# A change to a kernel

A Trainium2 kernel in Tile. Each change is traced through the code before it is run; then its result is given, and at the end why.

## The inputs

From the reference program:

~~~python
D_MODEL = 1024
BATCH = 1
SEQ = 256
DEPTH = 2
PLE_DIM = 256
N_EVEN = (DEPTH + 1) // 2
N_ODD = DEPTH // 2
DA_HEADS = 4
DA_HEAD_DIM = 64
DA_V_DIM = 2 * DA_HEAD_DIM
DA_QK_WIDTH = DA_HEADS * 2 * DA_HEAD_DIM
DA_WIDTH = DA_HEADS * DA_V_DIM
ROPE_THETA = 500000.0
ROT_DIM = DA_HEAD_DIM // 4
Q_BLOCK = 128
SC_WIDTH = 512
SC_WIDTH_CONV = 3
EVEN_IN_WIDTH = 3 * DA_QK_WIDTH // 2 * 2 // 2 * 0 + DA_QK_WIDTH * 2 + DA_WIDTH + 3 * SC_WIDTH
GM_WIDTH = D_MODEL
GM_GROUPS = 8
GM_GROUP_CH = GM_WIDTH // GM_GROUPS
GM_CHUNK = 128
D_FF = 2816
N_EXPERTS = 8
TOP_K = 2
MOE_BLOCK = 256
RMS_EPS = 1e-6
LN_EPS = 1e-5
kernel_name = "hybrid_diffattn_shortconv_gmlp_moe_ple"
_drawn_inputs = setup_inputs
def setup_inputs(seed: int = 0) -> dict:
    key = jax.random.key(seed)
    ks = list(jax.random.split(key, 40))
    cnt = [0]
    def nk():
        cnt[0] += 1
        return ks[cnt[0] - 1]
    def nrm(shape, scale):
        return scale * jax.random.normal(nk(), shape, jnp.float32)
    def gain(shape):
        return 1.0 + nrm(shape, 0.05)
    x = nrm((BATCH, SEQ, D_MODEL), 1.0)
    p = nrm((DEPTH, BATCH, SEQ, PLE_DIM), 1.0)
    positions = (jax.random.randint(nk(), (BATCH, 1), 0, 1024, jnp.int32)
                 + jnp.arange(SEQ, dtype=jnp.int32)[None, :])
    dsc = D_MODEL ** -0.5
    return {
        "x": x,
        "p": p,
        "positions": positions,
        "ln_mix": gain((DEPTH, D_MODEL)),
        "ln_ffn": gain((DEPTH, D_MODEL)),
        "ln_ple": gain((DEPTH, D_MODEL)),
        "a_w_in": nrm((N_EVEN, D_MODEL, EVEN_IN_WIDTH), dsc),
        "a_lambda": nrm((N_EVEN, 4, DA_HEAD_DIM), 0.1),
        "a_subln": gain((N_EVEN, DA_V_DIM)),
        "a_conv_w": nrm((N_EVEN, SC_WIDTH, SC_WIDTH_CONV), SC_WIDTH_CONV ** -0.5),
        "a_w_out": nrm((N_EVEN, DA_WIDTH + SC_WIDTH, D_MODEL), (DA_WIDTH + SC_WIDTH) ** -0.5),
        "ffn_w1": nrm((N_EVEN, D_MODEL, D_FF), dsc),
        "ffn_w3": nrm((N_EVEN, D_MODEL, D_FF), dsc),
        "ffn_w2": nrm((N_EVEN, D_FF, D_MODEL), D_FF ** -0.5),
        "c_w_in": nrm((N_ODD, D_MODEL, 2 * GM_WIDTH), dsc),
        "c_ln_g": gain((N_ODD, GM_WIDTH)),
        "c_ln_b": nrm((N_ODD, GM_WIDTH), 0.02),
        "c_w_s": nrm((N_ODD, GM_GROUPS, GM_CHUNK, GM_CHUNK), GM_CHUNK ** -0.5),
        "c_b_s": 1.0 + nrm((N_ODD, GM_GROUPS, GM_CHUNK), 0.1),
        "c_w_out": nrm((N_ODD, GM_WIDTH, D_MODEL), GM_WIDTH ** -0.5),
        "router_w": nrm((N_ODD, D_MODEL, N_EXPERTS), dsc),
        "moe_w1": nrm((N_ODD, N_EXPERTS, D_MODEL, D_FF), dsc),
        "moe_w3": nrm((N_ODD, N_EXPERTS, D_MODEL, D_FF), dsc),
        "moe_w2": nrm((N_ODD, N_EXPERTS, D_FF, D_MODEL), D_FF ** -0.5),
        "ple_gate": nrm((DEPTH, D_MODEL, D_MODEL), dsc),
        "ple_proj": nrm((DEPTH, PLE_DIM, D_MODEL), PLE_DIM ** -0.5),
        "final_norm": gain((D_MODEL,)),
    }
def setup_inputs(seed=0):
    import zlib
    import numpy as np
    out = dict(_drawn_inputs(seed))
    spreads = {}
    factors = {'ln_ple': 3.459, 'c_ln_b': 4.948, 'c_ln_g': 3.056}
    for name, (base, spread) in spreads.items():
        noise = np.random.default_rng([zlib.crc32(name.encode()), seed]).standard_normal(out[name].shape)
        drawn = base * np.exp(spread * noise) if base else spread * noise
        out[name] = jnp.asarray(drawn.astype(out[name].dtype))
    for name, factor in factors.items():
        out[name] = (out[name] * factor).astype(out[name].dtype)
    return out
~~~

## The kernel

This version passes the check below. Parts that the changes do not touch are left out, as marked.

~~~python
import math
from contextlib import ExitStack
import numpy as np
import concourse.bass as bass
import concourse.tile as tile
from concourse import mybir
# ... lines 7 to 12 stand in the diff
ALU = mybir.AluOpType
AX = mybir.AxisListType
PSUM = bass.MemoryType.PSUM
P = 128
D = 1024
F = 2816
NE = 8
CAP = 128
SLICES = [384] * 6 + [256] * 2
SOFF = [sum(SLICES[:i]) for i in range(len(SLICES))]
# ... lines 23 to 40 stand in the diff
        off = 0
        for n in lens:
            self.chunks.append((i, off, n))
            off += n
    def rows(self, units):
        total = sum(u[3] for u in units)
        room = total % RAWC or RAWC
        i = 0
        while i < len(units):
            j, n = i, 0
            while j < len(units) and n < room:
                n += units[j][3]
                j += 1
            assert n == room
            parts, off, a = [], 0, i
            while a < j:
                b = a + 1
                while b < j and units[b][0] is units[a][0] and units[b][2:] == units[a][2:] \
                        and units[b][1] == units[b - 1][1] + 1:
                    b += 1
                w, k, c0, n1 = units[a]
                src = w[k * P:(k + b - a) * P, c0:c0 + n1].rearrange("(k p) f -> p k f", p=P)
                parts.append((off, n1, b - a, src))
                off += n1 * (b - a)
                a = b
            r = room % CVC or CVC
            self.add(parts, [r] + [CVC] * ((room - r) // CVC))
            i, room = j, RAWC
    def slab(self, w, s):
# ... lines 70 to 91 stand in the diff
        self.n_conv += 1
        if self.n_conv == len(self.chunks) or self.chunks[self.n_conv][0] != ti:
            self.loaded.pop(0)
# ... lines 95 to 101 stand in the diff
        hi, lo, m = self.cur
        o = self.pos
        self.pos += n
        assert self.pos <= m
        return hi[:, o:o + n], lo[:, o:o + n]
@with_exitstack
def decoder_trunk(ctx: ExitStack, tc: tile.TileContext, x, p, positions, ln_mix, ln_ffn, ln_ple, a_w_in,
                  a_lambda, a_subln, a_conv_w, a_w_out, ffn_w1, ffn_w3, ffn_w2, c_w_in, c_ln_g, c_ln_b,
                  c_w_s, c_b_s, c_w_out, router_w, moe_w1, moe_w3, moe_w2, ple_gate, ple_proj, final_norm,
                  out, stop=None):
# ... lines 112 to 125 stand in the diff
            ring = fixed[name]
# ... lines 127 to 151 stand in the diff
    pp1, pg1 = ple_proj[1], ple_gate[1]
    st.rows([(pp0, k, 0, 1024) for k in range(2)])
    for s in range(NSL):
        st.slab(ffn_w1[0], s)
        st.slab(ffn_w3[0], s)
    w2f = ffn_w2[0]
    st.rows([(w2f, k, 0, 1024) for k in range(22)])
    st.rows([(pg0, k, 0, 1024) for k in range(8)])
    for c in (1024, 0):
        st.rows([(ci, k, c, 1024) for k in range(8)])
    st.rows([(co, k, 0, 1024) for k in range(8)])
    def w2rows(w, s):
        return [(w, SOFF[s] // P + j, 0, 1024) for j in range(SLICES[s] // P)]
    steps = [(e, s) for e in range(NE) for s in range(NSL)]
# ... lines 166 to 184 stand in the diff
    nc.sync.dma_start(lam_in, bcast(a_lambda, 256))
    subl = cst.tile([P, 1], F32, name="subl")
    nc.sync.dma_start(subl, a_subln.rearrange("o p -> p o"))
    cw = cst.tile([P, 4, 3], F32, name="cw")
    nc.sync.dma_start(cw, a_conv_w[0].rearrange("(j p) w -> p j w", p=P))
    rw = cst.tile([P, 8, NE], F32, name="rw")
    nc.sync.dma_start(rw, router_w[0].rearrange("(k p) e -> p k e", p=P))
    st.prefetch()
    jp = cst.tile([P, P], F32, name="jp")
    G.iota(jp, pattern=[[1, P]], base=0, channel_multiplier=-1, allow_small_or_imprecise_dtypes=True)
    iota = cst.tile([P, P], F32, name="iota")
    G.iota(iota, pattern=[[1, P]], base=0, channel_multiplier=0, allow_small_or_imprecise_dtypes=True)
    ident = cst.tile([P, P], F32, name="ident")
# ... lines 198 to 221 stand in the diff
        def lo(self, k, tb=None):
# ... lines 223 to 232 stand in the diff
            for j in range(4):
                c = (q * 4 + j) * P
                T.transpose(b[:, j * P:(j + 1) * P], src[:, c:c + P], ident)
            bv = b.rearrange("p (a c) -> p a c", a=4)
            hi = tr.h[q][:, :, tb * P:(tb + 1) * P]
            S.activation(hi, bv, AF.Copy)
            V.tensor_sub(tr.l[q][:, :, tb * P:(tb + 1) * P], bv, hi.bitcast(F32))
    def norm_T(g, name, keep=False):
        tr, kept = Tr(name), []
        for tb in range(2):
            hn = t4(name="hn")
# ... lines 244 to 247 left out
    def mm3(o, ah, al, bh, bl, first, last, **kw):
        T.matmul(o, ah, bh, start=first, stop=False, **kw)
        T.matmul(o, ah, bl, start=False, stop=False, **kw)
        T.matmul(o, al, bh, start=False, stop=last, **kw)
    def lin_tok(tr, ks, banks, first=0, last=0, done=None, hook=None):
        todo = [(i, k, hf) for i, k in enumerate(ks) for hf in range(2)]
# ... lines 254 to 256 left out
        for gi, grp in enumerate(groups):
            ws = [st.take(512) for _ in grp]
# ... lines 259 to 281 left out
        for tb in range(2):
# ... lines 283 to 290 left out
    kk = cst.tile([P, 2, 8], F32, name="kk")
    MAGIC = 12582912.0
    V.tensor_scalar(kk, ang, 1.0 / (2 * math.pi), MAGIC, op0=ALU.mult, op1=ALU.add)
    V.tensor_scalar(kk, kk, MAGIC, None, op0=ALU.subtract)
# ... lines 295 to 297 left out
    for c in (c1, c2, c3):
        V.scalar_tensor_tensor(ang, kk, -c, ang, op0=ALU.mult, op1=ALU.add)
    V.tensor_scalar(ang, ang, 3.1415925, -3.1415925, op0=ALU.min, op1=ALU.max)
    sin = cst.tile([P, 2, 8], F32, name="sin")
    cos = cst.tile([P, 2, 8], F32, name="cos")
    S.activation(sin, ang, AF.Sin)
    S.activation(cos, ang, AF.Sin, scale=0.5)
    V.tensor_mul(cos, cos, cos)
    V.tensor_scalar(cos, cos, -2.0, 1.0, op0=ALU.mult, op1=ALU.add)
    lam = cst.tile([P, 1], F32, name="lam")
    ls = cst.tile([P, 2], F32, name="ls")
    junk = t4(name="junk")
    for i in range(2):
        V.scalar_tensor_tensor(junk[:, :64], lam_in[:, i * 128:i * 128 + 64], 1.0,
                               lam_in[:, i * 128 + 64:i * 128 + 128], op0=ALU.mult, op1=ALU.mult,
# ... lines 313 to 331 stand in the diff
            cb = cos[:, tb:tb + 1, :].to_broadcast([P, 16, 8])
            sb = sin[:, tb:tb + 1, :].to_broadcast([P, 16, 8])
            r = t4((P, 4, 16, 8), name="rope")
            t1, t2 = t[:, :, 0:8], t[:, :, 8:16]
# ... lines 336 to 341 left out
            yield
            for hf, dst in ((0, qT), (1, kT)):
                b = bank("qkT")
                for j in range(4):
                    c = hf * 512 + j * P
# ... lines 347 to 403 stand in the diff
        bv = b.rearrange("p (a c) -> p a c", a=4)
        hi = cat.h[0][:, :, qb * P:(qb + 1) * P]
# ... lines 406 to 440 stand in the diff
            V.tensor_scalar(cv[:, j], cg[:, j], cw[:, j, 2:3], None, op0=ALU.mult)
            V.scalar_tensor_tensor(cv[:, j, 1:], cg[:, j, :255], cw[:, j, 1:2], cv[:, j, 1:],
                                   op0=ALU.mult, op1=ALU.add)
            V.scalar_tensor_tensor(cv[:, j, 2:], cg[:, j, :254], cw[:, j, 0:1], cv[:, j, 2:],
                                   op0=ALU.mult, op1=ALU.add)
    def conv_out(i, b):
# ... lines 447 to 474 stand in the diff
            for j in range(2):
                T.transpose(b[:, j * 256 + tb * P:j * 256 + (tb + 1) * P], pt[:, tb, j * P:(j + 1) * P], ident)
        bv = b.rearrange("p (a c) -> p a c", a=2)
        S.activation(pT[0], bv, AF.Copy)
        V.tensor_sub(pT[1], bv, pT[0].bitcast(F32))
        bk = [[bank("pp") for _ in range(2)] for _ in range(2)]
        for k in range(2):
            for hf in range(2):
                wh, wl = st.take(512)
# ... lines 484 to 497 stand in the diff
                sl = slice(hf * 512, (hf + 1) * 512)
                S.activation(gt[:, sl], bk[tb][hf], AF.Sigmoid)
                V.tensor_mul(gt[:, sl], gt[:, sl], pps[tb][:, sl])
                V.tensor_add(h[:, tb, sl], h[:, tb, sl], gt[:, sl])
        lin_tok(hT, range(8), bk, 4, 6, done)
# ... lines 503 to 512 stand in the diff
        for bks in (ab, b3):
            for k in range(8):
                wh, wl = st.take(SLICES[s])
                feat_piece(hT, k, wh, wl, nb, bks, 0, k == 0, k == 7)
        gt = t4((P, 4, 256), name="sil")
        for i in range(len(ab)):
            n = min(2, nb - 2 * i)
            f0 = SOFF[s] // P + 2 * i
            sl = gt[:, 2 * i:2 * i + n].rearrange("p a c -> p (a c)")
            S.activation(sl, ab[i][:, :n * 256], AF.Silu)
            V.tensor_mul(sl, b3[i][:, :n * 256], sl)
            for j in range(n):
# ... lines 525 to 531 stand in the diff
    ple(g_ple0, pps)
# ... lines 533 to 567 stand in the diff
        vn.append(t)
    lin_tok(hT, range(8), bk, 4, 6, vdone)
    ub = [bank("up") for _ in range(4)]
    for k in range(8):
# ... lines 572 to 578 stand in the diff
    for i in range(4):
        b = bank("sgp")
        for j in range(2):
            gi = 2 * i + j
            for tb in range(2):
                T.matmul(b[:, j * 256 + tb * P:j * 256 + (tb + 1) * P], vn[tb][:, gi * P:(gi + 1) * P],
                         wsT[:, gi], start=j == 0 and tb == 0, stop=True, skip_group_check=True)
        tmp = t4((P, 2, 2, P), name="sgt")
        V.tensor_add(tmp, b.rearrange("p (a t c) -> p a t c", a=2, t=2),
                     bs[:, 2 * i:2 * i + 2][:, :, None, :].to_broadcast([P, 2, 2, P]))
        tv = tmp.rearrange("p a t c -> p a (t c)")
        V.tensor_mul(tv, tv, uT[i // 2][:, (i % 2) * 2:(i % 2) * 2 + 2])
        hi = sg.h[i // 2][:, (i % 2) * 2:(i % 2) * 2 + 2]
# ... lines 592 to 601 stand in the diff
    rank = cst.tile([P, 2, NE], F32, name="rank")
    for tb in range(2):
        t = t4(name="hnk")
        rms(tb, g_ffn1, t)
        hn.append(t)
        tT = t4((P, 8, P), name="hnT")
        for q in range(2):
            b = bank("tp")
            for j in range(4):
                c = (q * 4 + j) * P
                T.transpose(b[:, j * P:(j + 1) * P], t[:, c:c + P], ident)
            S.activation(tT[:, q * 4:q * 4 + 4].rearrange("p a c -> p (a c)"), b, AF.Copy)
        b = bank("lg")
        for k in range(8):
            T.matmul(b[:, :NE], tT[:, k], rw[:, k], start=k == 0, stop=k == 7)
        lg = sm(NE, name="lg")
        V.tensor_copy(lg, b[:, :NE])
        m8 = sm(NE, name="m8")
        V.max(m8, lg)
        i8 = sm(NE, U32, name="i8")
# ... lines 622 to 632 left out
        V.tensor_scalar(g0[:, 0:1], df, 1.0, None, op0=ALU.add)
        V.reciprocal(g0[:, 0:1], g0[:, 0:1])
        V.tensor_mul(g0[:, 1:2], df, g0[:, 0:1])
        V.tensor_scalar(Gt[:, tb], oh[:, :NE], g0[:, 0:1], None, op0=ALU.mult)
        V.scalar_tensor_tensor(Gt[:, tb], oh[:, NE:], g0[:, 1:2], Gt[:, tb], op0=ALU.mult, op1=ALU.add)
    b = bank("rk")
    T.matmul(b[:, 0:NE], before, A[:, 0], start=True, stop=True, skip_group_check=True)
    T.matmul(b[:, NE:2 * NE], before, A[:, 1], start=False, stop=False, skip_group_check=True)
    T.matmul(b[:, NE:2 * NE], ones, A[:, 0], start=False, stop=True, skip_group_check=True)
    T.matmul(b[:, 2 * NE:3 * NE], ones, A[:, 0], start=False, stop=False, skip_group_check=True)
    T.matmul(b[:, 2 * NE:3 * NE], ones, A[:, 1], start=False, stop=True, skip_group_check=True)
    V.tensor_scalar(rank, A, -1e4, 1e4, op0=ALU.mult, op1=ALU.add)
    V.tensor_add(rank.rearrange("p t e -> p (t e)"), b[:, 0:2 * NE], rank.rearrange("p t e -> p (t e)"))
    cnt = cst.tile([P, NE + 1], F32, name="cnt")
    V.tensor_copy(cnt[:, :NE], b[:, 2 * NE:3 * NE])
    V.reduce_max(cnt[:, NE:NE + 1], cnt[:, :NE], axis=AX.X)
    cnt_i = cst.tile([P, NE + 1], I32, name="cnt_i")
    V.tensor_copy(cnt_i, cnt)
    rank2 = cst.tile([P, 2, NE], F32, name="rank2")
    V.tensor_scalar(rank2, rank, -float(CAP), None, op0=ALU.add)
    def prep(e, rk):
# ... lines 654 to 660 stand in the diff
                k = q * 4 + j
                for tb in range(2):
                    T.matmul(b[:, j * P:(j + 1) * P], hn[tb][:, k * P:(k + 1) * P], so[:, tb],
                             start=j == 0 and tb == 0, stop=tb == 1, skip_group_check=True)
            hi = xh[:, q * 4:q * 4 + 4].rearrange("p a c -> p (a c)")
            S.activation(hi, b, AF.Copy)
            V.tensor_sub(xl[:, q * 4:q * 4 + 4].rearrange("p a c -> p (a c)"), b, hi.bitcast(F32))
        b = bank("gp")
        for tb in range(2):
            T.transpose(b[:, tb * P:(tb + 1) * P], so[:, tb], ident)
        for tb in range(2):
            T.matmul(b[:, 256:257], so[:, tb], Gt[:, tb, e:e + 1], start=False, stop=tb == 1,
                     skip_group_check=True)
        gs = ohp.tile([P, 256], F32R, tag="gs", name="gs")
        S.activation(gs, b[:, :256], AF.Copy)
        gg = ohp.tile([P, 1], F32, tag="gg", name="gg")
        V.tensor_copy(gg, b[:, 256:257])
        return dict(xh=xh, xl=xl, gs=gs, gg=gg, y=None)
    def up(c, s, stream):
# ... lines 680 to 691 stand in the diff
    def turn(g, s):
        n = SLICES[s]
# ... lines 694 to 700 stand in the diff
    def down(c, s, t, stream):
        if c["y"] is None:
            c["y"] = [bank("y") for _ in range(2)]
        nb = SLICES[s] // P
        for j in range(nb):
            for hf in range(2):
                wh, wl = stream.take(512)
# ... lines 708 to 714 stand in the diff
            V.scalar_tensor_tensor(c["yl"][:, sl], c["y"][hf], c["gg"], c["yh"][:, sl].bitcast(F32),
                                   op0=ALU.mult, op1=ALU.subtract)
    def combine(c):
        for tb in range(2):
            for hf in range(2):
                sl = slice(hf * 512, (hf + 1) * 512)
                b = bank("cb")
# ... lines 722 to 728 stand in the diff
            g = up(ctxs[e], s, stream)
            if done is not None:
                combine(done)
                done = None
            if prev is not None:
                pe, ps, pt = prev
                down(ctxs[pe], ps, pt, stream)
                if ps == NSL - 1:
# ... lines 737 to 754 stand in the diff
    with tc.If(cmax > CAP):
# ... lines 756 to 762 stand in the diff
                experts(es, rank2, st2)
# ... lines 764 to 773 stand in the diff
        'a_w_out', 'ffn_w1', 'ffn_w3', 'ffn_w2', 'c_w_in', 'c_ln_g', 'c_ln_b', 'c_w_s', 'c_b_s', 'c_w_out',
        'router_w', 'moe_w1', 'moe_w3', 'moe_w2', 'ple_gate', 'ple_proj', 'final_norm']
_OUTS = [((1, 256, 1024), 'float32')]
def kernel(**inputs):
    import concourse.bacc as _bacc
    from concourse.bass_utils import run_bass_kernel_spmd as _run
    nc = _bacc.Bacc("TRN2", target_bir_lowering=False, num_devices=1)
    arrays, args = {}, []
    for name in _INS:
        a = np.ascontiguousarray(inputs[name])
        arrays[f"in_{name}_dram"] = a
        args.append(nc.dram_tensor(f"in_{name}_dram", a.shape, mybir.dt.from_np(a.dtype),
                                   kind="ExternalInput").ap())
    for i, (shape, dtype) in enumerate(_OUTS):
        args.append(nc.dram_tensor(f"out_{i}_dram", shape, mybir.dt.from_np(np.dtype(dtype)),
# ... lines 789 to 793 left out
~~~

## The check

Each version is built for the chip and then run in the instruction-level simulator with its race detector on. The run must end, and the outputs must be finite and agree with the reference within bounds. A version can fail by a data race, a semaphore race, a deadlock, NaN or inf, wrong values, a read of memory that it has not written, or a refusal by the build. The simulator fills memory that was never written with NaN and refuses most reads of bytes that still belong to an earlier tile. Tile gives a tile its slot at its first write; tiles of one tag take their slots in the order in which the code first writes them, while other ready work may be reordered; a deadlock over slots is found when the kernel is built. The race detector takes semaphore waits and drains, with what follows from them, as order. Queue order serves between TensorE's matmuls and transposes, except in the row-tile case below; on another engine it does not order a compute instruction's write after an earlier compute instruction's read, whatever the distance. It also counts as data races, when nothing orders them, two engines on one PSUM bank and 32-partition quadrant, reads included; two matmuls from different row tiles of one tiling mode into one bank and quadrant; and two Pool instructions in which different Q7 cores both read or both write the same 16 partitions, the cores being counted from each operand's start partition. A wait on an engine's compute instruction covers its earlier compute instructions. Most reads of SBUF or PSUM bytes last written under another tensor's name are refused, padding included.

## Change 1, to the kernel above

~~~diff
--- before.py
+++ after.py
@@ -7,6 +7,7 @@
 from concourse._compat import with_exitstack
 F32 = mybir.dt.float32
 F32R = mybir.dt.float32r
+BF = mybir.dt.bfloat16
 I32 = mybir.dt.int32
 U32 = mybir.dt.uint32
 AF = mybir.ActivationFunctionType
@@ -23,18 +24,15 @@
 NSL = len(SLICES)
 RAWC = 3072
 CVC = 1536
-MANUAL = False
-RAWB = 6
-CVB = 3
-T4B = 20
+RAWA, RAWB = 5, 3
+CVA, CVB = 3, 1
 class Stream:
-    def __init__(self, nc, raw_pool, cv_pool, depth, ring=None):
-        self.ring = ring
-        self.nc, self.rp, self.cp, self.depth = nc, raw_pool, cv_pool, depth
+    def __init__(self, nc, raws, cvs, ring=None):
+        self.nc, self.raws, self.cvs, self.ring = nc, raws, cvs, ring
         self.specs, self.loaded, self.n_load = [], [], 0
         self.chunks, self.ready, self.n_conv = [], [], 0
         self.cur, self.pos, self.n_use = None, 0, 0
-        self.limit = None
+        self.limit, self.base, self.n_spare = None, 0, 0
     def add(self, parts, lens):
         i = len(self.specs)
         self.specs.append(parts)
@@ -70,22 +68,34 @@
         n = SLICES[s]
         src = w[:, SOFF[s]:SOFF[s] + n].rearrange("(k p) f -> p k f", p=P)
         self.add([(0, n, 8, src)], [4 * n, 4 * n])
-    def prefetch(self):
-        while self.n_load < len(self.specs) and len(self.loaded) < self.depth:
+    def prefetch(self, most=99):
+        depth = sum(n for _, n in self.raws) if not self.ring else len(self.ring)
+        while self.n_load < len(self.specs) and len(self.loaded) < min(depth, most):
             if self.ring:
-                t = self.ring[self.n_load % len(self.ring)]
+                t = self.ring[self.n_load % depth]
             else:
-                t = self.rp.tile([P, RAWC], F32, tag="raw", name="raw")
+                q = (self.n_load - self.base) % depth
+                pool = self.raws[0][0] if q < self.raws[0][1] else self.raws[1][0]
+                t = pool.tile([P, RAWC], F32, tag="raw", name="raw")
             for off, w, m, src in self.specs[self.n_load]:
                 self.nc.sync.dma_start(t[:, off:off + w * m].rearrange("p (k f) -> p k f", k=m), src)
             self.loaded.append((self.n_load, t))
             self.n_load += 1
+    def spare(self):
+        n = len(self.loaded) + self.n_spare
+        depth = sum(n for _, n in self.raws)
+        q = (self.n_load + self.n_spare - self.base) % depth
+        assert n < depth and self.n_load == len(self.specs)
+        self.n_spare += 1
+        return (self.raws[0][0] if q < self.raws[0][1] else self.raws[1][0]).tile([P, RAWC], F32, tag="raw",
+                                                                                 name="raw")
     def _convert(self):
         ti, off, n = self.chunks[self.n_conv]
         idx, raw = self.loaded[0]
         assert idx == ti
-        hi = self.cp.tile([P, CVC], F32R, tag="whi", name="whi")
-        lo = self.cp.tile([P, CVC], F32R, tag="wlo", name="wlo")
+        cp = self.cvs[self.n_conv % len(self.cvs)]
+        hi = cp.tile([P, CVC], F32R, tag="whi", name="whi")
+        lo = cp.tile([P, CVC], F32R, tag="wlo", name="wlo")
         self.nc.scalar.activation(hi[:, :n], raw[:, off:off + n], AF.Copy)
         self.nc.vector.tensor_sub(lo[:, :n], raw[:, off:off + n], hi[:, :n].bitcast(F32))
         self.ready.append((hi, lo, n))
@@ -95,7 +105,7 @@
             self.prefetch()
     def take(self, n):
         if self.cur is None or self.pos == self.cur[2]:
-            while self.n_conv < min(self.limit or len(self.chunks), self.n_use + CVB):
+            while self.n_conv < min(self.limit or len(self.chunks), self.n_use + len(self.cvs)):
                 self._convert()
             self.cur, self.pos = self.ready.pop(0), 0
             self.n_use += 1
@@ -112,14 +122,16 @@
     nc = tc.nc
     V, S, T, G = nc.vector, nc.scalar, nc.tensor, nc.gpsimd
     cst = ctx.enter_context(tc.tile_pool(name="cst", bufs=1))
-    rawp = ctx.enter_context(tc.tile_pool(name="rawp", bufs=RAWB))
-    cvp = ctx.enter_context(tc.tile_pool(name="cvp", bufs=CVB))
-    t4p = ctx.enter_context(tc.tile_pool(name="t4p", bufs=T4B))
     smp = ctx.enter_context(tc.tile_pool(name="smp", bufs=4))
     ohp = ctx.enter_context(tc.tile_pool(name="ohp", bufs=2))
-    psp = ctx.enter_context(tc.tile_pool(name="psp", bufs=8, space=PSUM))
-    if MANUAL:
-        ctx.enter_context(tc.manual_schedule())
+    psp = ctx.enter_context(tc.tile_pool(name="psp", bufs=4, space=PSUM))
+    rawp = ctx.enter_context(tc.tile_pool(name="rawp", bufs=RAWA))
+    cvp = ctx.enter_context(tc.tile_pool(name="cvp", bufs=CVA))
+    t4p = ctx.enter_context(tc.tile_pool(name="t4p", bufs=6))
+    scope = ExitStack()
+    ctx.enter_context(scope)
+    cvp2 = scope.enter_context(tc.tile_pool(name="cvp2", bufs=CVB))
+    big = [scope.enter_context(tc.tile_pool(name="t4b", bufs=14))]
     fixed = {}
     def t4(shape=(P, 1024), dt=F32, name="t4"):
         if name in fixed:
@@ -127,25 +139,30 @@
             ring.append(ring.pop(0))
             return ring[-1]
         return t4p.tile(list(shape), dt, tag="t4", name=name)
-    def bank(name="bank"):
-        return psp.tile([P, 512], F32, tag="bank", name=name)
+    def tb4(shape=(P, 1024), dt=F32, name="tb4"):
+        if name in fixed:
+            return t4(shape, dt, name)
+        return big[0].tile(list(shape), dt, tag="tb4", name=name)
+    def bank(name="bank", g="B"):
+        return psp.tile([P, 512], F32, tag="bank" + g, name=name)
     def sm(n=1, dt=F32, name="s"):
         return smp.tile([P, n], dt, tag=f"s{n}{dt}", name=name)
     def bcast(src, n, off=0):
         return bass.AP(tensor=src.tensor, offset=src.offset + off, ap=[[0, P], [1, n]])
     h = cst.tile([P, 2, D], F32, name="h")
     xs = x[0].rearrange("(t p) d -> p t d", p=P)
-    for tb in range(2):
-        nc.sync.dma_start(h[:, tb], xs[:, tb])
-    def gain(src, i):
+    def gain(src, i, eng=nc.gpsimd):
         t = t4(name="gain")
-        nc.sync.dma_start(t, bcast(src, D, i * D))
+        eng.dma_start(t, bcast(src, D, i * D))
         return t
-    g_mix0 = gain(ln_mix, 0)
-    st = Stream(nc, rawp, cvp, RAWB)
+    nc.sync.dma_start(h[:, 0], xs[:, 0])
+    g_mix0 = gain(ln_mix, 0, nc.sync)
+    nc.sync.dma_start(h[:, 1], xs[:, 1])
+    st = Stream(nc, [(rawp, RAWA)], [cvp] * CVA + [cvp2] * CVB)
     wi = a_w_in[0]
     CQK, CV, CB, CC, CH = 0, 1024, 1536, 2048, 2560
-    st.rows([(wi, k, CQK, 1024) for k in range(8)] + [(wi, k, c, 512) for c in (CV, CC, CH, CB) for k in range(8)])
+    st.rows([(wi, 0, CQK, 1024)])
+    st.rows([(wi, k, CQK, 1024) for k in range(1, 8)] + [(wi, k, c, 512) for c in (CV, CC, CH, CB) for k in range(8)])
     wo = a_w_out[0]
     st.rows([(wo, k, 0, 1024) for k in (4, 5, 6, 7, 0, 1, 2, 3)])
     pp0, pg0, ci, co = ple_proj[0], ple_gate[0], c_w_in[0], c_w_out[0]
@@ -166,19 +183,23 @@
     m1 = [moe_w1[0, e] for e in range(NE)]
     m3 = [moe_w3[0, e] for e in range(NE)]
     m2 = [moe_w2[0, e] for e in range(NE)]
-    def add_steps(stream, steps):
+    def add_steps(stream, steps, extra=None):
         prev = None
         for e, s in steps:
             stream.slab(m1[e], s)
             stream.slab(m3[e], s)
             if prev is not None:
                 stream.rows(w2rows(m2[prev[0]], prev[1]))
+            if extra and (e, s) == extra[0]:
+                stream.rows(extra[1])
             prev = (e, s)
         stream.rows(w2rows(m2[prev[0]], prev[1]))
-    add_steps(st, steps)
+    moe_tile, moe_chunk = len(st.specs), len(st.chunks)
+    at_pp1 = (NE - 1, 3)
+    add_steps(st, steps, (at_pp1, [(pp1, k, 0, 1024) for k in range(2)]))
     st.limit = len(st.chunks)
-    st.rows([(pp1, k, 0, 1024) for k in range(2)])
     st.rows([(pg1, k, 0, 1024) for k in range(8)])
+    st.prefetch(2)
     pos_i = cst.tile([P, 2], I32, name="pos_i")
     nc.sync.dma_start(pos_i, positions.rearrange("o (t p) -> p (o t)", p=P))
     lam_in = cst.tile([P, 256], F32, name="lam_in")
@@ -198,24 +219,26 @@
     V.tensor_scalar(ident, jp, 0.0, None, op0=ALU.is_equal)
     before = cst.tile([P, P], F32, name="before")
     V.tensor_scalar(before, jp, 0.0, None, op0=ALU.is_gt)
-    maskneg = cst.tile([P, P], F32, name="maskneg")
-    V.tensor_scalar(maskneg, jp, 0.0, -1e30, op0=ALU.is_gt, op1=ALU.mult)
+    identb = cst.tile([P, P], BF, name="identb")
+    V.tensor_scalar(identb, jp, 0.0, None, op0=ALU.is_equal)
+    maskb = cst.tile([P, P], BF, name="maskb")
+    V.tensor_scalar(maskb, jp, 0.0, -1e30, op0=ALU.is_gt, op1=ALU.mult)
     ones = cst.tile([P, P], F32, name="ones")
     V.memset(ones, 1.0)
     mhalf = cst.tile([P, 4], F32, name="mhalf")
     V.memset(mhalf, -0.5)
-    def rstd_of(ss, n, eps, m=1):
+    def rstd_of(ms, eps, m=1):
         v = sm(m, name="var")
-        V.tensor_scalar(v, ss, 1.0 / n, eps, op0=ALU.mult, op1=ALU.add)
+        G.tensor_scalar(v, ms, eps, None, op0=ALU.add)
         r = sm(m, name="rstd")
         G.tensor_tensor(r, v, mhalf[:, :m], op=ALU.pow)
         return r
-    def split_t4(shape, name):
-        return t4(shape, F32R, name + "h"), t4(shape, F32R, name + "l")
     class Tr:
-        def __init__(self, name, nb=8):
-            self.h = [t4((P, 4, 256), F32R, name + "h") for _ in range((nb + 3) // 4)]
-            self.l = [t4((P, 4, 256), F32R, name + "l") for _ in range((nb + 3) // 4)]
+        def __init__(self, name, nb=8, small=0):
+            nt = (nb + 3) // 4
+            al = [tb4] * (nt - small) + [t4] * small
+            self.h = [f((P, 4, 256), F32R, name + "h") for f in al]
+            self.l = [f((P, 4, 256), F32R, name + "l") for f in al]
         def hi(self, k, tb=None):
             a = self.h[k // 4][:, k % 4]
             return a if tb is None else a[:, tb * P:(tb + 1) * P]
@@ -223,10 +246,12 @@
             a = self.l[k // 4][:, k % 4]
             return a if tb is None else a[:, tb * P:(tb + 1) * P]
     def rms(tb, g, dst):
-        ss = sm(name="ss")
-        S.activation(dst, h[:, tb], AF.Square, accum_out=ss)
-        r = rstd_of(ss, D, 1e-6)
-        V.scalar_tensor_tensor(dst, h[:, tb], r, g, op0=ALU.mult, op1=ALU.mult)
+        ms = sm(name="ms")
+        S.activation(dst, h[:, tb], AF.Square, scale=D ** -0.5, accum_out=ms)
+        r = rstd_of(ms, 1e-6)
+        for hf in range(2):
+            sl = slice(hf * 512, (hf + 1) * 512)
+            V.scalar_tensor_tensor(dst[:, sl], h[:, tb, sl], r, g[:, sl], op0=ALU.mult, op1=ALU.mult)
     def transpose_split(tr, src, tb, nblk=8):
         for q in range(nblk // 4):
             b = bank("tp")
@@ -313,19 +338,20 @@
                                accum_out=ls[:, i:i + 1])
     S.activation(ls, ls, AF.Exp)
     V.tensor_sub(lam, ls[:, 0:1], ls[:, 1:2])
+    nlam = cst.tile([P, 1], F32, name="nlam")
     lam_init = 0.8 - 0.6 * math.exp(0.0)
-    V.tensor_scalar(lam, lam, lam_init, None, op0=ALU.add)
+    V.tensor_scalar(nlam, lam, lam_init, -1.0, op0=ALU.add, op1=ALU.mult)
     V.tensor_scalar(subl, subl, 1.0 - lam_init, None, op0=ALU.mult)
     cat = Tr("cat")
-    qk = [t4(name="qk") for _ in range(2)]
-    vv = t4((P, 2, 512), name="v")
-    bk = [[bank("qkp") for _ in range(2)] for _ in range(2)]
+    qk = [tb4(name="qk") for _ in range(2)]
+    vv = tb4((P, 2, 512), name="v")
+    bk = [[bank("qkp", "A") for _ in range(2)] for _ in range(2)]
     lin_tok(hT, range(8), bk, 4, 6)
     for tb in range(2):
         for hf in range(2):
-            S.activation(qk[tb][:, hf * 512:(hf + 1) * 512], bk[tb][hf], AF.Copy)
-    qT = t4((P, 4, 256), name="qT")
-    kT = t4((P, 4, 256), name="kT")
+            S.activation(qk[tb][:, hf * 512:(hf + 1) * 512], bk[tb][hf], AF.Copy, scale=0.125 if hf == 0 else 1.0)
+    qT = tb4((P, 4, 256), name="qT")
+    kT = tb4((P, 4, 256), name="kT")
     def attn_pre():
         for tb in range(2):
             t = qk[tb].rearrange("p (g d) -> p g d", d=64)
@@ -347,57 +373,51 @@
                     T.transpose(b[:, j * P:(j + 1) * P], qk[tb][:, c:c + P], ident)
                 S.activation(dst[:, :, tb * P:(tb + 1) * P], b.rearrange("p (a c) -> p a c", a=4), AF.Copy)
             yield
-    W = {}
-    def attn_scores():
-        for qb in range(2):
-            n = (qb + 1) * P
-            for hd in range(4):
-                sc = [bank("sc") for _ in range(2)]
-                for c in range(2):
-                    T.matmul(sc[c][:, :n], qT[c * 64:(c + 1) * 64, hd, qb * P:(qb + 1) * P],
-                             kT[c * 64:(c + 1) * 64, hd, :n], start=True, stop=True)
-                mx = sm(2, name="mx")
-                su = sm(2, name="su")
-                e = t4((P, 4, 256), name="e")
-                for c in range(2):
-                    dg = sc[c][:, qb * P:n]
-                    V.tensor_add(dg, dg, maskneg)
-                    V.reduce_max(mx[:, c:c + 1], sc[c][:, :n], axis=AX.X)
-                V.tensor_scalar(mx, mx, -0.125, None, op0=ALU.mult)
-                for c in range(2):
-                    S.activation(e[:, c, :n], sc[c][:, :n], AF.Exp, bias=mx[:, c:c + 1], scale=0.125,
-                                 accum_out=su[:, c:c + 1])
-                V.reciprocal(su, su)
-                lr = sm(name="lr")
-                V.tensor_mul(lr, lam, su[:, 1:2])
-                V.tensor_scalar(e[:, 1, :n], e[:, 1, :n], lr, None, op0=ALU.mult)
-                V.scalar_tensor_tensor(e[:, 2, :n], e[:, 0, :n], su[:, 0:1], e[:, 1, :n],
-                                       op0=ALU.mult, op1=ALU.subtract)
-                W[qb, hd] = e
-                yield
-                if hd % 2:
-                    for hh in (hd - 1, hd):
-                        b = bank("wT")
-                        for kb in range(qb + 1):
-                            T.transpose(b[:, kb * P:(kb + 1) * P], W[qb, hh][:, 2, kb * P:(kb + 1) * P], ident)
-                        S.activation(W[qb, hh][:, 3, :n], b[:, :n], AF.Copy)
-                    yield
+    wT = [tb4((P, 4, 256), name="wTs") for _ in range(2)]
+    sums = [cst.tile([P, 2, 4], F32, name=f"sums{i}") for i in range(2)]
+    def attn_unit(qb, hd):
+        n = (qb + 1) * P
+        sc = [bank("sc") for _ in range(2)]
+        for c in range(2):
+            T.matmul(sc[c][:, qb * P:n], identb, maskb, start=True, stop=False, skip_group_check=True)
+            T.matmul(sc[c][:, :n], qT[c * 64:(c + 1) * 64, hd, qb * P:(qb + 1) * P],
+                     kT[c * 64:(c + 1) * 64, hd, :n], start=False, stop=True, skip_group_check=True)
+        nm = sm(2, name="nm")
+        su = sums[qb][:, :, hd:hd + 1]
+        e = t4((P, 3, 256), name="e")
+        for c in range(2):
+            V.tensor_reduce(nm[:, c:c + 1], sc[c][:, :n], axis=AX.X, op=ALU.max, negate=True)
+        for c in range(2):
+            S.activation(e[:, c, :n], sc[c][:, :n], AF.Exp, bias=nm[:, c:c + 1], accum_out=su[:, c])
+        lr = sm(2, name="lr")
+        V.reciprocal(lr[:, 0:1], su[:, 1])
+        V.scalar_tensor_tensor(lr[:, 1:2], su[:, 0], nlam, lr[:, 0:1], op0=ALU.mult, op1=ALU.mult)
+        V.scalar_tensor_tensor(e[:, 2, :n], e[:, 1, :n], lr[:, 1:2], e[:, 0, :n], op0=ALU.mult, op1=ALU.add)
+        b = bank("wT")
+        for kb in range(qb + 1):
+            T.transpose(b[:, kb * P:(kb + 1) * P], e[:, 2, kb * P:(kb + 1) * P], ident)
+        S.activation(wT[qb][:, hd, :n], b[:, :n], AF.Copy)
     def attn_pv(qb):
         o = bank("pv")
         for hd in range(4):
             for kb in range(qb + 1):
-                T.matmul(o[:, hd * P:(hd + 1) * P], W[qb, hd][:, 3, kb * P:(kb + 1) * P],
+                T.matmul(o[:, hd * P:(hd + 1) * P], wT[qb][:, hd, kb * P:(kb + 1) * P],
                          vv[:, kb, hd * P:(hd + 1) * P], start=hd == 0 and kb == 0, stop=kb == qb,
                          skip_group_check=True)
-        yield
-        ss = sm(4, name="ss4")
+        r0 = sm(4, name="r0")
+        V.reciprocal(r0, sums[qb][:, 0])
+        rn = sm(4, name="rn")
+        V.tensor_scalar(rn, r0, P ** -0.5, None, op0=ALU.mult)
+        ms = sm(4, name="ms4")
         ot = t4(name="ot")
         for hd in range(4):
-            S.activation(ot[:, 512:512 + P], o[:, hd * P:(hd + 1) * P], AF.Square, accum_out=ss[:, hd:hd + 1])
-        r = rstd_of(ss, P, 1e-6, 4)
+            S.activation(ot[:, 512:512 + P], o[:, hd * P:(hd + 1) * P], AF.Square, scale=rn[:, hd:hd + 1],
+                         accum_out=ms[:, hd:hd + 1])
+        r = rstd_of(ms, 1e-6, 4)
+        G.tensor_mul(r, r, r0)
         for hd in range(4):
-            S.activation(ot[:, hd * P:(hd + 1) * P], o[:, hd * P:(hd + 1) * P], AF.Copy, scale=r[:, hd:hd + 1])
-        yield
+            V.tensor_scalar(ot[:, hd * P:(hd + 1) * P], o[:, hd * P:(hd + 1) * P], r[:, hd:hd + 1], None,
+                            op0=ALU.mult)
         b = bank("oT")
         for hd in range(4):
             T.transpose(b[:, hd * P:(hd + 1) * P], ot[:, hd * P:(hd + 1) * P], ident)
@@ -406,35 +426,40 @@
         S.activation(hi, bv, AF.Copy, scale=subl)
         V.scalar_tensor_tensor(cat.l[0][:, :, qb * P:(qb + 1) * P], bv, subl, hi.bitcast(F32),
                                op0=ALU.mult, op1=ALU.subtract)
-        yield
     def attn():
         yield from attn_pre()
-        yield from attn_scores()
+        for qb in range(2):
+            for hd in range(4):
+                attn_unit(qb, hd)
+                yield
+        for qb in range(2):
+            attn_pv(qb)
+            yield
     ag = attn()
     def hook():
         next(ag, None)
-    vb = [bank("vp") for _ in range(2)]
+    vb = [bank("vp", "A") for _ in range(2)]
     for k in range(8):
         wh, wl = st.take(512)
         for tb in range(2):
             mm3(vb[tb], hT.hi(k, tb), hT.lo(k, tb), wh, wl, k == 0, k == 7)
-        if k >= 4:
+        if k % 2:
             hook()
     for tb in range(2):
         S.activation(vv[:, tb], vb[tb], AF.Copy)
-    def feat512(evac, hk):
-        bks = [bank("fp") for _ in range(2)]
+    def feat512(evac):
+        bks = [bank("fp", "A") for _ in range(2)]
         for k in range(8):
             wh, wl = st.take(512)
             feat_piece(hT, k, wh, wl, 4, bks, 0, k == 0, k == 7)
             if k % 2:
-                hk()
+                hook()
         for i in range(2):
             evac(i, bks[i])
     def half(t, i):
         return t[:, 2 * i:2 * i + 2].rearrange("p a c -> p (a c)")
-    cg = t4((P, 4, 256), name="cg")
-    cv = t4((P, 4, 256), name="cv")
+    cg = tb4((P, 4, 256), name="cg")
+    cv = tb4((P, 4, 256), name="cv")
     def conv_in(i, b):
         V.tensor_mul(half(cg, i), b, half(cg, i))
         for j in (2 * i, 2 * i + 1):
@@ -447,28 +472,21 @@
         V.tensor_mul(half(cv, i), b, half(cv, i))
         S.activation(half(cat.h[1], i), half(cv, i), AF.Copy)
         V.tensor_sub(half(cat.l[1], i), half(cv, i), half(cat.h[1], i).bitcast(F32))
-    feat512(lambda i, b: S.activation(half(cg, i), b, AF.Copy), hook)
-    feat512(conv_in, hook)
+    feat512(lambda i, b: S.activation(half(cg, i), b, AF.Copy))
+    feat512(conv_in)
+    feat512(conv_out)
     for _ in ag:
         pass
-    pvs = [attn_pv(0), attn_pv(1)]
-    def hook2():
-        for g in pvs:
-            next(g, None)
-    feat512(conv_out, hook2)
-    for g in pvs:
-        for _ in g:
-            pass
     g_ffn0 = gain(ln_ffn, 0)
-    bk = [[bank("op") for _ in range(2)] for _ in range(2)]
+    bk = [[bank("op", "A") for _ in range(2)] for _ in range(2)]
     lin_tok(cat, (4, 5, 6, 7, 0, 1, 2, 3), bk, 0, 6, residual(bk))
     if stop == "mix0":
         return finish()
     def load_p(i):
         pt = t4((P, 2, 256), name="pin")
-        nc.sync.dma_start(pt, p[i, 0].rearrange("(t p) d -> p t d", p=P))
+        nc.gpsimd.dma_start(pt, p[i, 0].rearrange("(t p) d -> p t d", p=P))
         return pt
-    def ple_p(pt):
+    def ple_p(pt, pool=None):
         pT = [t4((P, 2, 256), F32R, "pTh"), t4((P, 2, 256), F32R, "pTl")]
         b = bank("pT")
         for tb in range(2):
@@ -484,14 +502,14 @@
                 for tb in range(2):
                     mm3(bk[tb][hf], pT[0][:, k, tb * P:(tb + 1) * P], pT[1][:, k, tb * P:(tb + 1) * P],
                         wh, wl, k == 0, k == 1)
-        pps = [t4(name="pps") for _ in range(2)]
+        pps = [pool.tile([P, 1024], F32, tag="pps", name="pps") if pool else t4(name="pps") for _ in range(2)]
         for tb in range(2):
             for hf in range(2):
                 S.activation(pps[tb][:, hf * 512:(hf + 1) * 512], bk[tb][hf], AF.Copy)
         return pps
     def ple(g, pps):
         hT = norm_T(g, "hT")
-        bk = [[bank("pg") for _ in range(2)] for _ in range(2)]
+        bk = [[bank("pg", "A") for _ in range(2)] for _ in range(2)]
         def done(tb):
             gt = t4(name="gate")
             for hf in range(2):
@@ -503,10 +521,10 @@
     pin = load_p(0)
     hT = norm_T(g_ffn0, "hT")
     pps = ple_p(pin)
-    gT = Tr("gT", 22)
+    gT = Tr("gT", 22, 1)
     for s in range(NSL):
         nb = SLICES[s] // P
-        ab = [bank("ap") for _ in range(2)]
+        ab = [bank("ap", "A") for _ in range(2)]
         b3 = [bank("b3p") for _ in range(2)] if nb == 3 else [bank("b3p")]
         if nb == 2:
             ab = ab[:1]
@@ -525,7 +543,7 @@
                 S.activation(gT.hi(f0 + j), gt[:, 2 * i + j], AF.Copy)
                 V.tensor_sub(gT.lo(f0 + j), gt[:, 2 * i + j], gT.hi(f0 + j).bitcast(F32))
     g_ple0 = gain(ln_ple, 0)
-    bk = [[bank("f2") for _ in range(2)] for _ in range(2)]
+    bk = [[bank("f2", "A") for _ in range(2)] for _ in range(2)]
     lin_tok(gT, range(22), bk, 0, 6, residual(bk))
     if stop == "ffn0":
         return finish()
@@ -533,35 +551,37 @@
     if stop == "ple0":
         return finish()
     g_mix1 = gain(ln_mix, 1)
-    ws = t4((P, 8, P), name="ws")
-    nc.sync.dma_start(ws, c_w_s[0].rearrange("g t s -> t g s"))
-    bs = t4((P, 8, P), name="bs")
-    nc.sync.dma_start(bs, bcast(c_b_s, 1024).rearrange("p (g t) -> p g t", g=8))
+    ws = tb4((P, 8, P), name="ws")
+    nc.gpsimd.dma_start(ws, c_w_s[0].rearrange("g t s -> t g s"))
+    bs = tb4((P, 8, P), name="bs")
+    nc.gpsimd.dma_start(bs, bcast(c_b_s, 1024).rearrange("p (g t) -> p g t", g=8))
     g_ln = gain(c_ln_g, 0)
     b_ln = gain(c_ln_b, 0)
     G.affine_select(ws, ws, pattern=[[0, 8], [-1, P]], compare_op=ALU.is_ge, fill=0.0, base=0,
                     channel_multiplier=1)
-    wsT = t4((P, 8, P), name="wsT")
+    wsT = tb4((P, 8, P), name="wsT")
     for q in range(2):
         b = bank("wsT")
         for j in range(4):
             T.transpose(b[:, j * P:(j + 1) * P], ws[:, q * 4 + j], ident)
         S.activation(wsT[:, q * 4:q * 4 + 4].rearrange("p a c -> p (a c)"), b, AF.Copy)
     hT = norm_T(g_mix1, "hT")
-    bk = [[bank("vvp") for _ in range(2)] for _ in range(2)]
+    bk = [[bank("vvp", "A") for _ in range(2)] for _ in range(2)]
     vn = []
     def vdone(tb):
-        t = t4(name="vvn")
+        t = tb4(name="vvn")
         s2 = sm(2, name="s2")
         for hf in range(2):
             S.activation(t[:, hf * 512:(hf + 1) * 512], bk[tb][hf], AF.Gelu, accum_out=s2[:, hf:hf + 1])
         nmu = sm(name="nmu")
         V.tensor_add(nmu, s2[:, 0:1], s2[:, 1:2])
         V.tensor_scalar(nmu, nmu, -1.0 / D, None, op0=ALU.mult)
+        nms = sm(name="nms")
+        V.tensor_scalar(nms, nmu, D ** -0.5, None, op0=ALU.mult)
         ss = sm(name="ssv")
         junk = t4(name="junk")
-        S.activation(junk, t, AF.Square, bias=nmu, accum_out=ss)
-        r = rstd_of(ss, D, 1e-5)
+        S.activation(junk, t, AF.Square, bias=nms, scale=D ** -0.5, accum_out=ss)
+        r = rstd_of(ss, 1e-5)
         V.tensor_scalar(t, t, nmu, r, op0=ALU.add, op1=ALU.mult)
         V.tensor_mul(t, t, g_ln)
         V.tensor_add(t, t, b_ln)
@@ -572,7 +592,7 @@
         for hf in range(2):
             wh, wl = st.take(512)
             feat_piece(hT, k, wh, wl, 4, ub[hf * 2:hf * 2 + 2], 0, k == 0, k == 7)
-    uT = [t4((P, 4, 256), name="uT") for _ in range(2)]
+    uT = [tb4((P, 4, 256), name="uT") for _ in range(2)]
     for i in range(4):
         S.activation(uT[i // 2][:, (i % 2) * 2:(i % 2) * 2 + 2].rearrange("p a c -> p (a c)"), ub[i], AF.Gelu)
     sg = Tr("sg")
@@ -592,10 +612,17 @@
         S.activation(hi, tv, AF.Copy)
         V.tensor_sub(sg.l[i // 2][:, (i % 2) * 2:(i % 2) * 2 + 2], tv, hi.bitcast(F32))
     g_ffn1 = gain(ln_ffn, 1)
-    bk = [[bank("cop") for _ in range(2)] for _ in range(2)]
+    bk = [[bank("cop", "A") for _ in range(2)] for _ in range(2)]
     lin_tok(sg, range(8), bk, 0, 6, residual(bk))
     if stop == "mix1":
         return finish()
+    scope.close()
+    big[0] = ctx.enter_context(tc.tile_pool(name="t4m", bufs=6))
+    ppp = ctx.enter_context(tc.tile_pool(name="ppp", bufs=2))
+    rawp2 = ctx.enter_context(tc.tile_pool(name="rawp2", bufs=RAWB))
+    st.raws, st.cvs, st.base = [(rawp, RAWA), (rawp2, RAWB)], [cvp] * CVA, moe_tile
+    assert st.n_use == len(st.chunks[:moe_chunk])
+    st.prefetch()
     hn = []
     A = cst.tile([P, 2, NE], F32, name="A")
     Gt = cst.tile([P, 2, NE], F32, name="Gt")
@@ -654,7 +681,7 @@
         so = ohp.tile([P, 2, P], F32, tag="so", name="so")
         for tb in range(2):
             V.tensor_scalar(so[:, tb], iota, rk[:, tb, e:e + 1], None, op0=ALU.is_equal)
-        xh, xl = split_t4((P, 8, P), "xg")
+        xh, xl = t4((P, 8, P), F32R, "xgh"), t4((P, 8, P), F32R, "xgl")
         for q in range(2):
             b = bank("xgp")
             for j in range(4):
@@ -680,12 +707,12 @@
         n = SLICES[s]
         r = []
         for nm in ("a", "b"):
-            o = bank(nm)
+            o = bank(nm, "A")
             for k in range(8):
                 wh, wl = stream.take(n)
                 mm3(o[:, :n], c["xh"][:, k], c["xl"][:, k], wh, wl, k == 0, k == 7)
             r.append(o)
-        g = t4((P, 2, 512), name="g")
+        g = tb4((P, 2, 512), name="g")
         S.activation(g[:, 0, :n], r[0][:, :n], AF.Silu)
         V.tensor_mul(g[:, 1, :n], r[1][:, :n], g[:, 0, :n])
         return g
@@ -694,7 +721,7 @@
         b = bank("gTp")
         for j in range(n // P):
             T.transpose(b[:, j * P:(j + 1) * P], g[:, 1, j * P:(j + 1) * P], ident)
-        t = t4((P, 2, 512), F32R, name="gTe")
+        t = tb4((P, 2, 512), F32R, name="gTe")
         S.activation(t[:, 0, :n], b[:, :n], AF.Copy)
         V.tensor_sub(t[:, 1, :n], b[:, :n], t[:, 0, :n].bitcast(F32))
         return t
@@ -708,7 +735,7 @@
                 mm3(c["y"][hf], t[:, 0, j * P:(j + 1) * P], t[:, 1, j * P:(j + 1) * P], wh, wl,
                     s == 0 and j == 0, s == NSL - 1 and j == nb - 1)
     def yevac(c):
-        c["yh"], c["yl"] = split_t4((P, 1024), "y")
+        c["yh"], c["yl"] = t4((P, 1024), F32R, "yh"), t4((P, 1024), F32R, "yl")
         for hf in range(2):
             sl = slice(hf * 512, (hf + 1) * 512)
             S.activation(c["yh"][:, sl], c["y"][hf], AF.Copy, scale=c["gg"])
@@ -722,7 +749,7 @@
                 T.matmul(b, c["gs"][:, tb * P:(tb + 1) * P], c["yh"][:, sl], start=True, stop=False)
                 T.matmul(b, c["gs"][:, tb * P:(tb + 1) * P], c["yl"][:, sl], start=False, stop=True)
                 V.tensor_add(h[:, tb, sl], b, h[:, tb, sl])
-    def experts(steps, rk, stream):
+    def experts(steps, rk, stream, extra=None):
         ctxs, prev, done = {steps[0][0]: prep(steps[0][0], rk)}, None, None
         last = steps[-1][0]
         for e, s in steps:
@@ -737,18 +764,22 @@
                     yevac(ctxs[pe])
                     done = ctxs.pop(pe)
             t = turn(g, s)
-            if s == 5 and e != last:
+            if s == NSL - 1 and e != last:
                 ctxs[e + 1] = prep(e + 1, rk)
+            if extra and (e, s) == at_pp1:
+                extra()
             prev = (e, s, t)
         pe, ps, pt = prev
         down(ctxs[pe], ps, pt, stream)
         yevac(ctxs[pe])
         combine(ctxs[pe])
-    experts(steps, rank, st)
+    pin1 = load_p(1)
+    pps1 = []
+    experts(steps, rank, st, lambda: pps1.extend(ple_p(pin1, ppp)))
     if stop == "moe":
         return finish()
     cmax = nc.values_load(cnt_i[0:1, NE:NE + 1], min_val=0, max_val=256)
-    raws = [rawp.tile([P, RAWC], F32, tag="raw", name="raw") for _ in range(2)]
+    raws = [st.spare() for _ in range(2)]
     fixed.update({k: [t4(sh, dt, k) for _ in range(n)] for k, sh, dt, n in (
         ("xgh", (P, 8, P), F32R, 1), ("xgl", (P, 8, P), F32R, 1), ("g", (P, 2, 512), F32, 2),
         ("gTe", (P, 2, 512), F32R, 2), ("yh", (P, 1024), F32R, 1), ("yl", (P, 1024), F32R, 1))})
@@ -756,7 +787,7 @@
         for e in range(NE):
             ce = nc.values_load(cnt_i[0:1, e:e + 1], min_val=0, max_val=256)
             with tc.If(ce > CAP):
-                st2 = Stream(nc, rawp, cvp, 2, raws)
+                st2 = Stream(nc, [], [cvp] * CVA, raws)
                 es = [(e, s) for s in range(NSL)]
                 add_steps(st2, es)
                 st2.prefetch()
@@ -764,10 +795,10 @@
     fixed.clear()
     st.limit = None
     g_ple1 = gain(ln_ple, 1)
-    ple(g_ple1, ple_p(load_p(1)))
+    ple(g_ple1, pps1)
     g_fin = gain(final_norm, 0)
     for tb in range(2):
-        o = t4(name="o")
+        o = tb4(name="o")
         rms(tb, g_fin, o)
         nc.sync.dma_start(out[0].rearrange("(t p) d -> p t d", p=P)[:, tb], o)
 _INS = ['x', 'p', 'positions', 'ln_mix', 'ln_ffn', 'ln_ple', 'a_w_in', 'a_lambda', 'a_subln', 'a_conv_w',
~~~

### Trace

1. The diff, hunk by hunk.
 - Constants: `BF` added; `RAWA, RAWB = 5, 3`, `CVA, CVB = 3, 1`; `MANUAL` and `T4B = 20` removed.
 - Stream: takes pool lists; `prefetch(most)` picks a raw pool by `q`; `spare()` is new; `_convert` picks a pool by `n_conv % len(cvs)`.
 - Pools: PSUM has 4 slots for each of `bankA` and `bankB`; `t4p` falls from 20 slots to 6; `cvp2` and `t4b` (14 slots, tag `tb4`) sit in a closable scope.
 - Loads: first weight unit has its own tile; gains and `p` move to the Pool queue; `pp1` moves into the MoE stream at step (7,3).
 - Attention: bf16 `identb`/`maskb` mask matmul, negated reduce, `wT`, `sums`, later normalisation.
 - Norms: scale goes into Square.
 - Layer 0 and layer 1 mixer: big tiles move to `tb4`, some banks to group A.
 - MoE: `scope.close()`, then `t4m` (6), `ppp` (2), `rawp2` (3); `g` and `gTe` use `tb4`; `xg*`, `y*`, `hn`, `pin` use `t4`; `prep(e+1)` moves from s=5 to s=7; `load_p(1)` precedes `experts`.
 - Tail: overflow path gets `st.spare()`; its `fixed` tiles still come from `t4`.

2. Does the new pool set fit? Old: 6×12 + 3×12 + 20×4 = 188 KiB. New before the scope closes: 5×12 + 3×12 + 6×4 + 12 + 14×4 = 188 KiB. After: 60 + 36 + 24 + 24 + 8 + 36 = 188 KiB. In `cst`, two 256-byte masks replace one of 512 bytes, and `nlam` and two `sums` are tiny. Growth is small.

3. Does closing the scope strand a converted chunk in `cvp2`? Chunks before MoE: 1 + 16 (in-projection), 6 (`wo`), 2 (`pp0`), 32 (slabs), 15 (`w2f`), 6 (`pg0`), 12 (`ci`), 6 (`co`), which is 96. At the last earlier take, `n_use` = 95, so `n_conv` goes to 99. Chunks 96, 97 and 98 map to 0, 1, 2 mod 4, all `cvp`; chunk 95 is in `cvp2` and is consumed. This is the purpose of the one-unit first tile. The assertion `st.n_use == 96` holds, so nothing is stranded.

4. Raw tiles at the switch: `moe_tile` = 49. Tile 49 is popped and tiles 50 to 54 are loaded in `rawp`'s 5 slots. `prefetch()` now has depth 8 and adds tiles 55 and 56 (q = 6, 7: `rawp2`) and 57 (q = 0: `rawp`), which waits for tile 50's conversion. The sync queue then waits on a conversion that needs no newer load, so it closes by itself.

5. The stream order at (7,3): `add_steps` emits m1, m3, w2 of (7,2), then `pp1`. `experts` does `up`, `down(prev)`, `turn`, `extra()`. The orders agree.

6. Do the B banks overflow in `extra()`? `c["y"] = [bank("y") ...]` holds two of four, and `ple_p` makes four `bank("pp")`. The hf=0 pair takes the two free slots. Its k=1 matmuls need only chunk data, not the hf=1 banks, so ready work can run ahead, the pair is evacuated, and the hf=1 pair follows. A tight place, but not a cycle in itself.

7. Slots of `t4p` before MoE. FFN 0: `gT` has one h and one l there (2), `pps` 2, `sil` 1, `g_ple0` 1, which is 6 and fits. `tb4` there holds 10 of `gT` plus 4 of `hT`, which is 14. In attention, `hT` 4, `qk` 2, `vv` 1, `qT`/`kT` 2, `wTs` 2, `cg`/`cv` 2 make 13; `cat` gets its slots only at its first writes, by when `qk` and `qT`/`kT` are free. These close.

8. Slots of `t4p` in MoE, where 20 became 6. Who holds them?
 - `t = t4(name="hnk")` twice: `hn` is read by every `prep` up to `prep(7)`. 2 slots.
 - `pin1 = load_p(1)` stands before `experts(...)`; `load_p` is `t4((P, 2, 256), name="pin")`. Its first write precedes those of all `xg` tiles, and its reader is `ple_p` at (7,3). 1 slot.
 - `xgh`, `xgl` of the current expert. 2 slots.
 - `yh`, `yl` from `yevac` to `combine`. 2 slots.
 `g` and `gTe` are in `tb4` and do not count.

9. First trips. `prep(0)` fills `xg(0)`: 5 of 6 used. At (0,7), `up(0,7)` ends the reads of `xg(0)`, and `prep(1)` takes two slots: `hn` 2 + `pin1` 1 + `xg(1)` 2 = 5. At (1,0), `down(0,7)` ends and `yevac` writes `yh(0)`, the sixth. `yl(0)` is the seventh. Which release can free a slot?
 - `yh(0)`: `combine(0)` reads it beside `yl(0)`. No.
 - `hn`: needs `prep(2)` to `prep(7)`, whose `xg` tiles come after `yl(0)` in tag order. No.
 - `pin1`: `ple_p`'s transposes write `bank("pT")`, which comes after the `cb` tiles of `combine(0)` in `bankB`. `y(0)` keeps two B banks until `yl(0)` is written. The first two `cb` tiles can start from `yh`, but cannot finish without `yl`, so all four slots are stuck and `pT` never starts.
 - `xg(1)`: released after `up(1,7)`. Its weights lie behind the w2 chunks of (1,0), which `down(1,0)` must consume into `y(1)`, again a B bank behind the `cb` tiles. With three `cvp` slots the stream stops there.
 Each release waits on `yl(0)`: a cycle over slots, on every order the scheduler can choose.

10. Could reordering let `pin1` take its slot later? No: tiles of one tag are first written in code order, and `pin1` precedes `xg(0)`.

11. The overflow path repeats the problem. `fixed.update` makes xgh 1, xgl 1, g 2, gTe 2, yh 1, yl 1, so 8 tiles with `t4(sh, dt, k)`, since the names are not yet in `fixed`. They are reused over all e, and `hn` is read by `prep` there too: 10 live tiles on 6 slots. The runtime `If` does not remove this at build time.

12. The remaining places, briefly. `spare()`: at the end only the three `pg1` tiles are loaded and `n_load == len(specs)`, so its assertion holds. The mask matmul sets the diagonal block with start, and the score matmul covers all n columns: on PSUM, the Trainium skill says that clear bits overwrite and set bits accumulate, which gives masked scores. Softmax algebra: exp0 − λ·(s0/s1)·exp1, later divided by s0, is the old difference. `G.tensor_mul(r, r, r0)` is in SBUF, so Pool may run it.

13. Ranking. Step 9's cycle comes first and is certain on every schedule; step 11's is a second one of the same kind. Both are met while the build allots slots, before simulation. The forecast is a deadlock over the `t4` slots, found by the build.

Verdict before the run: it deadlocks (chance of passing: 4 in 100).

### Result

The version deadlocked.

~~~text
DeadlockException: Deadlock detected!
Tile so_7568 (needed by I-7569, InstTensorScalarPtr from kernel.py::683) is waiting for a slot of tag 'so' (without tag= or offset=, a tile's tag is its name) of pool 'ohp' (bufs=2); all of that tag's slots are held by so_5748, so_6658.
Tile yl_4970 (needed by I-4972, InstTensorScalarPtr from kernel.py::742) is waiting for a slot of tag 't4' of pool 't4p' (bufs=6); all of that tag's slots are held by hnk_3855, hnk_3907, pin_3974, xgh_4841, xgl_4842, yh_4969.
Tile cb_5063 (needed by I-5064, InstMatmult from kernel.py::749) is waiting for a slot of tag 'bankB' of pool 'psp' (bufs=4); all of that tag's slots are held by cb_5055, cb_5059, y_4161, y_4162.
Tile raw_5198 (needed by I-5199, InstDMACopy from kernel.py::81) is waiting for a slot of tag 'raw' (without tag= or offset=, a tile's tag is its name) of pool 'rawp' (bufs=5); all of that tag's slots are held by raw_4895, raw_4930, raw_4958, raw_5003, raw_5038.
Tile whi_5160 (needed by I-5162, InstActivation from kernel.py::99) is waiting for a slot of tag 'whi' (without tag= or offset=, a tile's tag is its name) of pool 'cvp' (bufs=3); all of that tag's slots are held by whi_5018, whi_5034, whi_5144.
Tile raw_5164 (needed by I-5165, InstDMACopy from kernel.py::81) is waiting for a slot of tag 'raw' (without tag= or offset=, a tile's tag is its name) of pool 'rawp2' (bufs=3); all of that tag's slots are held by raw_4821, raw_5090, raw_5129.
If the tiles on a line above must be live at the same time, raise bufs= for their tag or give some of them another tag.
  line 821, in kernel: with tile.TileContext(nc) as tc:
~~~

## Trying a fix

Steps 8, 9 and 11 found it. `yl_4970` is the seventh `t4` tile on `bufs=6`, behind `hnk_3855`, `hnk_3907`, `pin_3974`, `xgh_4841`, `xgl_4842`, `yh_4969`. `pin1` and the overflow path's `g`/`gTe` tiles belong in `tb4`, which has room; `t4p` then needs six in both places.

~~~diff
--- before.py
+++ after.py
@@ -483,6 +483,6 @@
     if stop == "mix0":
         return finish()
-    def load_p(i):
-        pt = t4((P, 2, 256), name="pin")
+    def load_p(i, f=t4):
+        pt = f((P, 2, 256), name="pin")
         nc.gpsimd.dma_start(pt, p[i, 0].rearrange("(t p) d -> p t d", p=P))
         return pt
@@ -774,5 +774,5 @@
         yevac(ctxs[pe])
         combine(ctxs[pe])
-    pin1 = load_p(1)
+    pin1 = load_p(1, tb4)
     pps1 = []
     experts(steps, rank, st, lambda: pps1.extend(ple_p(pin1, ppp)))
@@ -781,7 +781,7 @@
     cmax = nc.values_load(cnt_i[0:1, NE:NE + 1], min_val=0, max_val=256)
     raws = [st.spare() for _ in range(2)]
-    fixed.update({k: [t4(sh, dt, k) for _ in range(n)] for k, sh, dt, n in (
-        ("xgh", (P, 8, P), F32R, 1), ("xgl", (P, 8, P), F32R, 1), ("g", (P, 2, 512), F32, 2),
-        ("gTe", (P, 2, 512), F32R, 2), ("yh", (P, 1024), F32R, 1), ("yl", (P, 1024), F32R, 1))})
+    fixed.update({k: [f(sh, dt, k) for _ in range(n)] for k, sh, dt, n, f in (
+        ("xgh", (P, 8, P), F32R, 1, t4), ("xgl", (P, 8, P), F32R, 1, t4), ("g", (P, 2, 512), F32, 2, tb4),
+        ("gTe", (P, 2, 512), F32R, 2, tb4), ("yh", (P, 1024), F32R, 1, t4), ("yl", (P, 1024), F32R, 1, t4))})
     with tc.If(cmax > CAP):
         for e in range(NE):
~~~

At (1,0) `t4p` now holds `hn` 2, `xg(1)` 2 and y 2, exactly six; the overflow path also needs six there and four in `tb4`. `pin1` leaves five `t4m` slots for `g` and `gTe`, and no space is added. Still open are the four `pp` banks beside two `y` banks in `extra()`, which rely on reordering, and the numerics and races that the build never reached. The counts close, so a pass is likelier than not. Chance of passing: 75 in 100.

The patched version passed the check.

The run confirms that the build completes and the outputs agree in the simulator; the patched version was not run on a chip. The patch cures the fault for the check. It gives up one of the six `t4m` slots while `pin` lives and keeps the early load. The `g`/`gTe` hunk was not run alone, so its need is not proven. The pass also covers the `pp` banks that the forecast left open.

## Why change 1 failed

The rule comes from the check's account of Tile: a tile gets its slot at its first write, tiles of one tag are first written in code order, and a deadlock over slots is found at the build. So a tile loaded before the expert loop and read in its last expert takes a slot from every handover between two experts. Before the change, tag `t4` had 20 slots and `load_p(1)` ran only after the experts.

On a chip. The build stops while the instructions are being ordered, so no program exists and nothing reaches a chip.

The trace in hindsight. Step 9 decided it, and its count holds. Step 1 is too broad in one place: it says that the gains move to the Pool queue, but `g_mix0 = gain(ln_mix, 0, nc.sync)` stays on the sync queue, which does not touch the verdict. Recounted: 188 KiB in all three pool sums, 96 chunks and 49 tiles before the experts, five slots after `prep(0)`. Step 11's second cycle (ten tiles on six slots) did not appear in the message and was not run alone; the patched version leaves four fixed tiles and two `hn` in `t4`. The lines of steps 3, 4, 6 and 12 stand in the patched version, which passed. Step 7's slot lifetimes rest partly on left-out lines of `norm_T` and `lin_tok`.

To carry over. When a change cuts a tag's `bufs` and moves a load ahead of a long loop, count the tiles of that tag live at the loop's handover between two items, with the early-loaded tile included, and follow whether any holder can be released without the next tile.
